# A change to a kernel

A Trainium2 kernel in raw Bass. Each change is traced through the code before it is run; then its result is given, and at the end why.

## The inputs

From the reference program:

~~~python
D_MODEL = 1024
BATCH = 1
SEQ = 1024
DEPTH = 1
HEAD_DIM = 64
D_ATTN = D_MODEL // 2
N_HEADS = D_ATTN // HEAD_DIM
DILATED_GROUPS = ((128, 1), (512, 4), (2048, 16))
N_GROUPS = len(DILATED_GROUPS)
N_QKV = 3 * N_GROUPS * N_HEADS * HEAD_DIM
D_HYENA = D_MODEL // 2
HYENA_ORDER = 2
FILTER_EMB = 33
FILTER_WIDTH = 64
DECAY_TARGET = 1e-2
FAST_DECAY_PCT = 0.3
SLOW_DECAY_PCT = 1.5
N_IN = N_QKV + D_ATTN + 3 * D_HYENA + D_HYENA + 2 * D_MODEL
DEEPNORM_ALPHA = (2 * DEPTH) ** 0.25
DEEPNORM_BETA = (8 * DEPTH) ** -0.25
LN_EPS = 1e-5
D_MIX = D_MODEL
SSM_WIDTH = D_MIX // 2
SSM_GROUP = 16
SSM_GROUPS = SSM_WIDTH // SSM_GROUP
SSM_STATE = 64
MLA_HEADS = 4
QK_NOPE = 128
QK_ROPE = 64
QK_DIM = QK_NOPE + QK_ROPE
V_HEAD = 128
MLA_WIDTH = MLA_HEADS * V_HEAD
Q_LORA = 256
KV_LORA = 128
PLE_DIM = 256
ROPE_THETA = 10000.0
Q_BLOCK = 128
RMS_EPS = 1e-6
DT_MIN = 1e-3
DT_MAX = 1e-1
MAX_POS_OFFSET = 4096
DEEPNORM_ALPHA_2 = (2 * DEPTH) ** 0.25
D_IN = sum(IN_SPLITS)
def setup_inputs(seed=0):
    out = dict(first_inputs(seed))
    for name, value in second_inputs(seed + 1).items():
        if name != "x":
            out[name + "_2"] = value
    return out
def setup_inputs(seed=0):
    import zlib
    import numpy as np
    out = dict(_drawn_inputs(seed))
    spreads = {}
    factors = {'b_ada': 4.304,
     'b_in': 5.459,
     'conv_b': 4.704,
     'filt_bias': 3.695,
     'b_out': 8.0,
     'ln_b': 5.656,
     'ln_emb_b_2': 2.901,
     'a_re_2': 64.0,
     'a_im_2': 64.0,
     'log_dt_2': 64.0,
     'b_re_2': 64.0,
     'b_im_2': 64.0,
     'c_re_2': 64.0,
     'c_im_2': 64.0,
     'w_glu_2': 7.655,
     'b_glu_2': 64.0,
     'q_norm_g_2': 8.0,
     'kv_norm_g_2': 8.0,
     'ln_b_2': 2.841}
    for name, (base, spread) in spreads.items():
        noise = np.random.default_rng([zlib.crc32(name.encode()), seed]).standard_normal(out[name].shape)
        drawn = base * np.exp(spread * noise) if base else spread * noise
        out[name] = __import__('jax').numpy.asarray(drawn.astype(out[name].dtype))
    for name, factor in factors.items():
        out[name] = (out[name] * factor).astype(out[name].dtype)
    return out
~~~

## The kernel

This version passes the check below. Parts that the changes do not touch are left out, as marked.

~~~python
import math
from contextlib import ExitStack
import numpy as np
import concourse.bass as bass
from concourse import mybir
fp32 = mybir.dt.float32
fp32r = mybir.dt.float32r
i32 = mybir.dt.int32
ALU = mybir.AluOpType
ACT = mybir.ActivationFunctionType
AX = mybir.AxisListType
P = 128
ARENA = 53200
S = 1024
D = 1024
KT = D // P
NT = S // P
HD = 64
CH = 512
# ... lines 20 to 50 left out
def shape_constants():
# ... lines 52 to 62 left out
    times = np.stack([-t[:, 0], -t[back, 0]])
    times[1, 0] = -1e4
# ... lines 65 to 73 left out
        same = np.abs(key[:, :P] - q)
# ... lines 75 to 80 left out
class Count:
    def __init__(self, sem):
        self.sem, self.n = sem, 0
    def by(self, ins):
        self.n += 1
        return ins.then_inc(self.sem, 1)
class Kernel:
    def __init__(self, nc, io):
        self.nc, self.io = nc, io
# ... lines 90 to 92 left out
        self.PS = self.ctx.enter_context(nc.psum_tensor("banks", [P, 8, 512], fp32))
# ... lines 94 to 99 left out
    def at(self, off, *dims):
        assert off + int(np.prod(dims)) <= ARENA, (off, dims)
        return self.shaped(self.A[:, off:off + int(np.prod(dims))], dims)
    def part(self, name, off, *dims):
# ... lines 104 to 128 left out
def bcast_rows(ap1d, n=P):
    return ap1d.partition_broadcast(n)
TILES = 10
IDENT = 0
# ... lines 133 to 135 left out
GATE = MODT + 16
# ... lines 137 to 140 left out
HT = 1408
# ... lines 142 to 145 left out
HT_HI = 42368
SLOT = [HT + 8192 + 4096 * i for i in range(8)]
assert SLOT[7] + 4096 == HT_HI
UB = HT_HI + 8192
MERGED, WRING = SLOT[5], SLOT[7]
# ... lines 151 to 155 left out
def reduced_sine_argument(nc, link, out, x, k, quarter=0.0, signal=None):
# ... lines 157 to 168 left out
def front(K):
    nc, io, PS = K.nc, K.io, K.PS
    flat = lambda banks: banks.rearrange("p a b -> p (a b)")
    tile = lambda slot, i, n=1: K.at(SLOT[slot] + CH * i, n * CH)
    def two(a, b):
        (sa, i), (sb, j) = a, b
        first, step = SLOT[sa] + CH * i, SLOT[sb] + CH * j - SLOT[sa] - CH * i
        assert step >= CH and first + 2 * step <= ARENA
        return K.A[:, first:first + 2 * step].rearrange("p (t c) -> p t c", t=2)[:, :, 0:CH]
    both = lambda slot, i: K.at(SLOT[slot] + CH * i, 2, CH)
# ... lines 179 to 194 stand in the diff
    assert o <= UB
    o = UB
    ub = K.at(o, S); o += S
    w4_late, delta, bias_late, tcol = K.at(o, CH), K.at(o + CH, CH), K.at(o + 2 * CH, CH), K.at(o + 3 * CH, 16)
# ... lines 199 to 205 stand in the diff
    pair_dest = [K.at(MERGED + S * t, S) for t in range(8)] + [K.at(V2, S), K.at(GAT, S)]
    w = io["w_in"][0].rearrange("(k p) n -> p k n", p=P)
    gate_rows = nc.dram_tensor("gate_rows", (1, D), fp32, kind="Internal").ap()
    spilled = nc.dram_tensor("filter_spectra", (2, P, 8 * CH), fp32, kind="Internal").ap()
    T_ALL = 16 + TILES
    X1, X2, GHY = 4, 8, 12
# ... lines 212 to 227 left out
    with ExitStack() as ctx:
        s = lambda n: K.sem("fr_" + n)
        zero_ready, row0_in, row1_in, small_in, gate_in, bias_in, filt_in, decay_in = (
            s(n) for n in ("zero", "row0_in", "row1_in", "small_in", "gate_in", "bias_in", "filt_in", "decay_in"))
        x_in, wada_in, mat_in, w_in = [s(f"x_in{i}") for i in range(4)], [s(f"wada_in{i}") for i in range(6)], [s(f"mat_in{n}") for n in range(8)], [s(f"w_in{b}") for b in range(2)]
# ... lines 233 to 241 stand in the diff
        y_ready = s("y")
        block = ctx.enter_context(nc.Block())
# ... lines 244 to 252 stand in the diff
            def load_matrix(name, l):
                sp.dma_start(mats[:, l, :], io[name][l]).then_inc(mat_in[l], 16)
            sp.dma_start(ident, io["ident"]).then_inc(row1_in, 16)
            sp.dma_start(posT[0:66, :], io["posT"]).then_inc(small_in, 16)
# ... lines 257 to 293 stand in the diff
            for l in range(8):
# ... lines 295 to 309 stand in the diff
            sp.dma_start(K.branches[1], K.at(SLOT[1], 4 * S)).then_inc(K.yhy_out, 16)
        @block.gpsimd
        def _(pool):
# ... lines 313 to 332 stand in the diff
            groups = ((f_ready, 0), (hs_ready, 0), (f_ready, 8), (hs_ready, 8), (z_taken, 0), (iv_ready, 0), (z_taken, 8), (iv_ready, 8))
# ... lines 334 to 338 left out
            def network(layer):
                if layer:
                    pe.wait_ge(fn_sin, layer)
                else:
                    pe.wait_ge(small_in, 16 * 7)
                n = 66 if layer == 0 else P
                src = posT if layer == 0 else hA
                for h in range(2):
                    last = nc.tensor.matmul(PS[:, h, :], wf[0:n, layer, :], src[0:n, h * 512:(h + 1) * 512], start=True, stop=True)
                last.then_inc(fn_mm, 1)
            def filter_rows(stage, t):
# ... lines 350 to 355 stand in the diff
                    last = nc.tensor.matmul(PS[:, 4 + 2 * (t % 2) + d, :], h3[HD * d:HD * d + HD, t * P:(t + 1) * P], w4[a][HD * d:HD * d + HD, :],
                                            start=True, stop=(d == 1 or t > 0))
# ... lines 358 to 373 stand in the diff
                pe.wait_ge(ready, done // 8 * 3 + LEAF_STEP[l])
                bank_free(g, l)
                ins = leaf_inputs(l, base, first)
# ... lines 377 to 381 left out
            def inverse(a, l):
# ... lines 383 to 385 left out
                H = spectrum(a, l)
# ... lines 387 to 397 left out
            def to_rows(T):
                pe.wait_ge(conv_done, T + 1)
# ... lines 400 to 407 stand in the diff
                    if T - 2 < X2:
                        pe.wait_ge(row_ready, T - 1)
                    elif T - 2 < GHY:
# ... lines 411 to 413 left out
                for h in range(2):
                    for k in range(KT):
                        if T == 0 and k % 2 == 0:
                            pe.wait_ge(h_rest, 4 * h + k // 2 + 1)
                        if h == 1 and k == 4 and 1 <= T <= X2:
# ... lines 419 to 507 stand in the diff
                    act.wait_ge(mod_done, 6)
                if stage == 1 and l == 0:
                    act.wait_ge(spill_out, 32)
                nc.scalar.copy(K.at(SLOT[1] + 2 * CH * l, 2 * CH), flat(PS[:, 4 + 2 * (l % 2):6 + 2 * (l % 2), :])).then_inc(hs_ready, 1)
            def round_weights(T):
                act.wait_ge(w_in[T % 2], 16 * (T // 2 + 1))
                nc.scalar.copy(w_parts[T % 2][0], w_slots[:, T % 2, :]).then_inc(w_hi, 1)
            def take_rows(T):
                act.wait_ge(t_done, T + 1)
                dst, c = (z_rows if T < X1 else x1_rows), T % 4
                if T == X1:
                    act.wait_ge(hs_mm, 16)
                for h in range(2):
                    last = nc.scalar.copy(dst[:, 4 * h:4 * h + 4, c * P:(c + 1) * P], PS[:, 2 * (T % 2) + h, :].rearrange("p (i c) -> p i c", c=P))
                last.then_inc(row_ready, 1)
# ... lines 523 to 529 stand in the diff
                bias = cols1[:, c:c + 1]
# ... lines 531 to 536 left out
                for h in range(2):
                    act.wait_ge(proj_mm, 2 * T + h + 1)
                    half = slice(h * 512, (h + 1) * 512)
                    src = PS[:, 2 * (T % 2) + h, :]
                    if T < GHY:
                        dst = ub if T < X2 else x2[:, T - X2, :]
# ... lines 543 to 545 left out
                    else:
                        t, dst = T - 16, pair_dest[T - 16][:, half]
                        if t in (1, 2, 4, 5, 7, 8):
                            src, dst = src.rearrange("p (n r) -> p r n", r=8), pair_dest[t].rearrange("p (r n) -> p r n", r=8)[:, :, 64 * h:64 * h + 64]
# ... lines 550 to 553 left out
            def take_inverse(a, l):
# ... lines 555 to 557 left out
                src, dst = PS[:, 4 + 2 * (l % 2):6 + 2 * (l % 2), :], inverse_tiles(l)
                if a == 0:
                    nc.scalar.copy(dst, src).then_inc(iv_ready, 1)
# ... lines 561 to 565 left out
            def network(layer):
                act.wait_ge(fn_arg, layer + 1)
                nc.scalar.activation(h3 if layer == 2 else hA, hA, ACT.Sin).then_inc(fn_sin, 1)
# ... lines 569 to 575 left out
            act.dma_start(rows[32:36, 1, :], io["b_glu_2"].rearrange("o (n p) -> (o n) p", p=P)).then_inc(row1_in, 16)
# ... lines 577 to 639 stand in the diff
            chain = Count(order)
            def link(ins, signal=None):
                signal = signal or chain
                signal.by(ins)
                dve.wait_ge(signal.sem, signal.n)
            arguments, rows_done, taken, products, convolved = Count(fn_arg), Count(f_ready), Count(z_taken), Count(prod), Count(conv_done)
            h_leaves, z_leaves = Count(hl_ready), Count(zl_ready)
            def axpy(out, a, scalar, b, op=ALU.add, signal=None):
                link(nc.vector.scalar_tensor_tensor(out, a, scalar, b, ALU.mult, op), signal)
# ... lines 649 to 651 left out
            def network(layer):
                dve.wait_ge(fn_mm, layer + 1)
                link(nc.vector.tensor_scalar(kk, flat(PS[:, 0:2, :]), mlpc[:, layer:layer + 1], mlpc[:, 3:4], ALU.add, ALU.mult))
# ... lines 655 to 668 stand in the diff
# ... lines 669 to 692 left out
            def convolve(T):
                dve.wait_ge(p_ready, T + 1)
                u = ub if T < X2 else x2[:, T - X2, :]
                src = flat(PS[:, 2 * (T % 2):2 * (T % 2) + 2, :])
                tap = lambda j: cols1[:, 72 + 12 * j + T:73 + 12 * j + T]
                link(nc.vector.tensor_tensor(u[:, 0:S:S - 1], u[:, 0:S:S - 1], edge[:, T, :], ALU.add))
                axpy(u[:, 1:S], src[:, 0:S - 1], tap(0), u[:, 1:S])
                axpy(u[:, 0:S - 1], src[:, 1:S], tap(2), u[:, 0:S - 1], ALU.add, convolved)
            def multiply(a, l):
                H = spectrum(a, l)
                hr, hi = H[:, 0, :], H[:, 1, :]
# ... lines 704 to 706 left out
                if a == 0 and l == 0:
                    dve.wait_ge(hs_ready, 16)
# ... lines 709 to 720 left out
            def recombine_cyclic(a):
# ... lines 722 to 727 left out
                even, odd, twist = two((4, 4), (4, 6)), two((4, 5), (4, 7)), two((4, 0), (6, 2))
                link(nc.vector.tensor_tensor(two((6, 4), (6, 6)), even, both(4, 2), ALU.subtract))
# ... lines 730 to 742 stand in the diff
                                      (tile(3, 4), tile(6, 0), tile(3, 1), ALU.add), (tile(6, 0), tile(3, 1), tile(6, 0), ALU.subtract)):
                    link(nc.vector.tensor_tensor(out, a, b, op))
                axpy(two((6, 3), (6, 7)), two((3, 4), (6, 0)), R2 * C8, two((4, 7), (6, 7)))
# ... lines 746 to 790 stand in the diff
            link(nc.vector.tensor_tensor(hyc, taps[1], b_hy, ALU.mult))
            link(nc.vector.tensor_tensor(hyc, hyc, cols1[:, 108:120], ALU.add))
# ... lines 793 to 817 stand in the diff
            cyclic(z_leaves)
            cyclic_b(z_leaves)
# ... lines 820 to 832 stand in the diff
            split_rows()
            cyclic(z_leaves)
            convolve(9)
# ... lines 836 to 845 left out
            for c in range(4):
                blocks = lambda v: v.rearrange("p (a b) -> p a b", b=P)
                yc = K.at(SLOT[6], 8, CH)[:, :, c * P:(c + 1) * P]
                dve.wait_ge(p_ready, GHY + c + 1)
# ... lines 850 to 867 left out
def dilated_attention(K):
    nc, io, PS = K.nc, K.io, K.PS
# ... lines 870 to 882 left out
    BIAS = V2 + S
    bias = K.at(BIAS, 2, 1536)
# ... lines 885 to 898 left out
    hT, cols1, ident = K.at(HT, KT, S), K.at(COLS1, N_COLS1), K.at(IDENT, P)
# ... lines 900 to 937 left out
    with ExitStack() as ctx:
# ... lines 939 to 950 left out
        def _(sp):
            def load(kind, T):
                if kind == "w":
                    if T >= TILES + 2:
                        sp.wait_ge(proj_mm, projected(T - 2))
                    c0 = tile_column(T) * P
                    sp.dma_start(w_slots[:, T % 2, :].rearrange("p (k n) -> p k n", n=P), w[:, :, c0:c0 + P]).then_inc(w_in[T % 2], 16)
# ... lines 958 to 962 left out
            for h in range(2):
                sp.dma_start(bias[:, h, :], io["dist"]).then_inc(dist_in, 16)
# ... lines 965 to 975 left out
            for k in range(KT):
                sp.dma_start(K.at(WOUT + k * D, D), wout[:, k, :]).then_inc(K.wout_in[k], 16)
            for n, v in enumerate((io["b_out"][0], io["ln_g"][0], io["ln_b"][0], io["ln_emb_g_2"], io["ln_emb_b_2"])):
                sp.dma_start(K.at(VECS + n * D, D), bcast_rows(v)).then_inc(K.vec_in, 16)
        @block.gpsimd
        def _(pool):
            def rest(kind, T):
                pool.wait_ge(w_hi, turn(kind, T))
                hi, lo = (w_parts if kind == "w" else wy_parts)[T % 2]
                raw = (w_slots if kind == "w" else wy_slots)[:, T % 2, :]
                nc.gpsimd.tensor_tensor(lo, raw, hi.bitcast(fp32), ALU.subtract).then_inc(w_rest, 1)
# ... lines 987 to 1008 left out
        def _(pe):
# ... lines 1010 to 1028 left out
            def scores(j, u):
                U = UNITS * j + u
# ... lines 1031 to 1055 left out
            def values(j, u):
                U = UNITS * j + u
# ... lines 1058 to 1128 left out
        def _(act):
            def round_weights(T):
                act.wait_ge(w_in[T % 2], 16 * ((T - TILES - 1) // 2 + 1))
                nc.scalar.copy(w_parts[T % 2][0], w_slots[:, T % 2, :]).then_inc(w_hi, 1)
# ... lines 1133 to 1153 left out
            def exponentials(j, u):
                U = UNITS * j + u
# ... lines 1156 to 1240 left out
        def _(dve):
            chain = Count(order)
            diff, weighed, outputs = Count(comb_d), Count(wts_ready), Count(y_ready)
            def link(ins, signal=chain):
                signal.by(ins)
                dve.wait_ge(signal.sem, signal.n)
            def take_scores(j, u):
                U = UNITS * j + u
# ... lines 1249 to 1264 left out
            def take_probabilities(j, u):
                U = UNITS * j + u
# ... lines 1267 to 1344 left out
        self.nc, self.dve, self.link, self.stat, self.var, self.std = nc, dve, link, stat, var_signal, std_sem
    def __call__(self, row, gamma, beta, final=None):
# ... lines 1347 to 1357 left out
    nc, io, PS = K.nc, K.io, K.PS
# ... lines 1359 to 1362 left out
    gate, merged, ident = K.at(GATE, D), K.at(MERGED, KT, S), K.at(IDENT, P)
# ... lines 1364 to 1368 left out
        x_in, mm, t_read, x_used, order = [s("x_in0"), s("x_in1")], s("mm"), s("t_read"), s("x_used"), s("order")
        var, std, row_ready, tr, tr_taken, gated = s("var"), s("std"), s("row"), s("tr"), s("tr_taken"), s("gated")
# ... lines 1371 to 1411 left out
            def take_columns(r):
                for g in range(2):
                    n = 2 * r + g
                    act.wait_ge(tr, n + 1)
                    nc.scalar.copy(x2T[:, 4 * g:4 * g + 4, r:S:8], PS[:, 4 + n % 4, :].rearrange("p (a b) -> p a b", b=P)).then_inc(tr_taken, 1)
# ... lines 1417 to 1426 left out
            def link(ins, signal=chain):
                signal.by(ins)
                dve.wait_ge(signal.sem, signal.n)
# ... lines 1430 to 1448 left out
TC = 8
NCH = S // TC
def s5_states(K):
    nc, io, PS = K.nc, K.io, K.PS
    ident, cols2, x2T = K.at(IDENT, P), K.at(COLS2, 64), K.at(X2T, KT, S)
# ... lines 1454 to 1458 left out
    M, U = K.at(S5M, 2, 16, P), K.at(S5U, 2, 16, P)
# ... lines 1460 to 1479 left out
    K.x2_rows = nc.dram_tensor("x2_rows", (P, NT * D), fp32, kind="Internal").ap()
# ... lines 1481 to 1619 left out
            def link(ins, signal=chain):
                signal.by(ins)
                dve.wait_ge(signal.sem, signal.n)
# ... lines 1623 to 1753 left out
    nc, io, PS = K.nc, K.io, K.PS
    ident, cols2, x2T = K.at(IDENT, P), K.at(COLS2, 64), K.at(X2T, KT, S)
# ... lines 1756 to 1782 left out
        rows_ready, l_tr, l_taken, sig_used = s("rows"), s("l_tr"), s("l_taken"), s("sig_used")
# ... lines 1784 to 1850 left out
            def round_weights(T):
                act.wait_ge(w_in[T % 2], 16 * (T // 2 + 1))
                nc.scalar.copy(w_parts[T % 2][0], w_slots[:, T % 2, :]).then_inc(w_hi, 1)
# ... lines 1854 to 1857 left out
            def take_projection(n):
                T, h = n // 2, n % 2
                if h == 0 and 1 <= T < 7:
                    round_weights(T + 1)
                act.wait_ge(proj_mm, n + 1)
                dst = (ysT if T < 4 else gmT)[:, T % 4, h * 512:(h + 1) * 512]
                nc.scalar.activation(dst, PS[:, 4 + h, :], ACT.Silu).then_inc(proj_ready, 1)
# ... lines 1865 to 1888 left out
            def link(ins, signal=chain):
                signal.by(ins)
                dve.wait_ge(signal.sem, signal.n)
# ... lines 1892 to 1933 left out
    nc, io, PS = K.nc, K.io, K.PS
    ident = K.at(IDENT, P)
# ... lines 1936 to 2071 left out
            def link(ins, signal=chain):
                signal.by(ins)
                dve.wait_ge(signal.sem, signal.n)
# ... lines 2075 to 2124 left out
    nc, io, PS = K.nc, K.io, K.PS
    ident = K.at(IDENT, P)
# ... lines 2127 to 2145 left out
        p_tr, p_taken, mix, u_ready, ut, u_hi, u_rest, pg, pp, sig, pp_used, var, std, row_ready = (s(n) for n in (
            "p_tr", "p_taken", "mix", "u", "ut", "u_hi", "u_rest", "pg", "pp", "sig", "pp_used", "var", "std", "row"))
# ... lines 2148 to 2254 left out
            def link(ins, signal=chain):
                signal.by(ins)
                dve.wait_ge(signal.sem, signal.n)
# ... lines 2258 to 2288 left out
    K = Kernel(nc, io)
# ... lines 2290 to 2309 left out
    arrays, io = {}, {}
# ... lines 2311 to 2313 left out
        io[name] = nc.dram_tensor(f"in_{name}", a.shape, mybir.dt.from_np(a.dtype), kind="ExternalInput").ap()
# ... lines 2315 to 2318 left out
~~~

## The check

Each version is built for the chip and then run in the instruction-level simulator with its race detector on. The run must end, and the outputs must be finite and agree with the reference within bounds. A version can fail by a data race, a semaphore race, a deadlock, NaN or inf, wrong values, a read of memory that it has not written, or a refusal by the build. The simulator fills memory that was never written with NaN and refuses most reads of bytes that still belong to an earlier tile.

## Change 1, to the kernel above

~~~diff
--- before.py
+++ after.py
@@ -179,16 +179,15 @@
     ident, cols1, cols2, modT, gate = K.at(IDENT, P), K.at(COLS1, N_COLS1), K.at(COLS2, 64), K.at(MODT, 16), K.at(GATE, D)
     mlpc, hyc, edge, mcol, one = K.at(MLPC, 4), K.at(HYC, 12), K.at(HYC + 12, 12, 2), K.at(MCOL, 1), K.at(ONE, 1)
     hT = K.at(HT, KT, S)
-    wada = [K.at(place, KT, 512) for place in (SLOT[3], SLOT[4], HT, HT + 4096, SLOT[1], SLOT[2])]
+    wada = [K.at(place, KT, 512) for place in (SLOT[3], SLOT[4], SLOT[1], SLOT[2], SLOT[1], SLOT[2])]
     mats = K.at(SLOT[0], 8, 512)
     posT, hA, kk = (K.at(SLOT[5] + S * n, S) for n in range(3))
-    xr = K.at(SLOT[6], NT, D)
+    xr = [K.at(SLOT[6], 4, D), K.at(SLOT[0], 4, D)]
     late = K.at(SLOT[5] + 4 * CH, 2, 2, CH)
-    gate_row, gate_bias = K.at(SLOT[5] + 4 * CH, D), K.at(SLOT[5] + 6 * CH, D)
+    gate_row, gate_bias = K.at(SLOT[5] + 4 * CH, CH), K.at(SLOT[5] + 6 * CH, D)
     o = HT_HI
-    mod = K.at(o, 2 * D); o += 2 * D
-    early = K.at(o, 4, 2, CH); o += 8 * CH
-    w4_first, bias_first = K.at(o, CH), K.at(o + CH, CH); o += 2 * CH
+    mod = K.at(o, D); o += D
+    w4_first, bias_first = K.at(SLOT[5], CH), K.at(SLOT[5] + CH, CH)
     wf = K.at(o, 3, P); o += 3 * P
     rows = K.at(o, 2, P); o += 2 * P
     stats, mv, rstd, nmr = K.at(o, NT, 12), K.at(o + 96, NT, 2), K.at(o + 112, NT), K.at(o + 120, NT); o += 128
@@ -199,7 +198,7 @@
     w4, bias_rows, h3 = [w4_late, w4_first], [bias_late, bias_first], gate
     z_rows, x1_rows = K.at(SLOT[6], NT, CH), K.at(SLOT[5], NT, CH)
     x2 = K.at(SLOT[1], 4, S)
-    ghy = [K.at(UB, S)] + [K.at(SLOT[0] + S * n, S) for n in range(3)]
+    ghy = [K.at(UB, S), K.at(UB + S, S), K.at(SLOT[0], S), K.at(SLOT[0] + S, S)]
     w_slots = K.at(WRING, 2, KT * P)
     w_parts = K.w_parts = [(K.part(f"fr_w{j}_hi", WRING + (2 + j) * KT * P, KT * P), K.part(f"fr_w{j}_rest", WRING + j * KT * P, KT * P)) for j in range(2)]
     K.h_parts = [(K.part(f"h{c}_hi", HT_HI + 2 * S * c, 2, S), K.part(f"h{c}_rest", HT + 2 * S * c, 2, S)) for c in range(KT // 2)]
@@ -233,9 +232,9 @@
         spill_out, h1_in = s("spill_out"), s("h1_in")
         order, rows_tr, rows_ready = s("order"), s("rows_tr"), s("rows_ready")
         fn_mm, fn_arg, fn_sin = s("fn_mm"), s("fn_arg"), s("fn_sin")
-        var, std, nmr_ready, norm_d, norm_a = s("var"), s("std"), s("nmr"), s("norm_d"), s("norm_a")
+        var, std, nmr_ready, norm_a = s("var"), s("std"), s("nmr"), s("norm_a")
         mod_done, mod_taken, col_done, modT_ready, gate_out, hyc_ready = s("mod_done"), s("mod_taken"), s("col"), s("modT"), s("gate_out"), s("hyc")
-        tr_done, hT_ready, h_hi, h_rest = s("tr"), s("hT"), s("h_hi"), s("h_rest")
+        tr_done, xt_taken, hT_ready, h_hi, h_rest = s("tr"), s("xt"), s("hT"), s("h_hi"), s("h_rest")
         f_mm, dec_ready, f_ready, hl_ready, hs_mm, hs_ready = s("f_mm"), s("dec"), s("f_ready"), s("hl"), s("hs_mm"), s("hs")
         zl_ready, zs_mm, z_taken, prod, iv_mm, iv_ready, z1_ready = s("zl"), s("zs_mm"), s("z_taken"), s("prod"), s("iv_mm"), s("iv"), s("z1")
         w_hi, w_rest, proj_mm, p_ready, conv_done, t_done, row_ready = s("w_hi"), s("w_rest"), s("proj"), s("p"), s("conv"), s("t"), s("row")
@@ -244,9 +243,7 @@
         @block.sync
         def _(sp):
             def load_w(T):
-                if T < 2:
-                    sp.wait_ge(tr_done, 16)
-                else:
+                if T >= 2:
                     sp.wait_ge(proj_mm, 2 * (T - 1))
                 c0 = tile_column(T) * P
                 sp.dma_start(w_slots[:, T % 2, :].rearrange("p (k n) -> p k n", n=P), w[:, :, c0:c0 + P]).then_inc(w_in[T % 2], 16)
@@ -257,37 +254,40 @@
             sp.wait_ge(zero_ready, 1)
             sp.dma_start(wf[0:33, 0, 0:HD], io["filt_w1"][0]).then_inc(small_in, 16)
             sp.dma_start(wf[33:66, 0, HD:P], io["filt_w1"][0]).then_inc(small_in, 16)
-            sp.dma_start(delta, bcast_rows(io["deltas"])).then_inc(decay_in, 16)
-            sp.dma_start(tcol, io["times"]).then_inc(decay_in, 16)
-            for i in range(4):
-                sp.dma_start(xr[:, 2 * i:2 * i + 2, :], io["x"][0, 2 * i * P:(2 * i + 2) * P, :].rearrange("(a p) n -> p a n", p=P)).then_inc(x_in[i], 16)
             for n, name in ((1, "filt_w2"), (2, "filt_w3")):
                 for d in range(2):
                     sp.dma_start(wf[HD * d:HD * d + HD, n, HD * d:HD * d + HD], io[name][0]).then_inc(small_in, 16)
+            for i in range(4):
+                sp.dma_start(xr[i // 2][:, i % 2 * 2:i % 2 * 2 + 2, :], io["x"][0, 2 * i * P:(2 * i + 2) * P, :].rearrange("(a p) n -> p a n", p=P)).then_inc(x_in[i], 16)
             sp.dma_start(rows[0:72, 0, :], io["b_in"].rearrange("o (n p) -> (o n) p", p=P)).then_inc(row0_in, 16)
             sp.dma_start(rows[72:108, 0, :], io["conv_w"].rearrange("o t (n p) -> (o t n) p", p=P)).then_inc(row0_in, 16)
             sp.dma_start(rows[108:120, 0, :], io["conv_b"].rearrange("o (n p) -> (o n) p", p=P)).then_inc(row0_in, 16)
-            for a in (1, 0):
+            sp.dma_start(delta, bcast_rows(io["deltas"])).then_inc(decay_in, 16)
+            sp.dma_start(tcol, io["times"]).then_inc(decay_in, 16)
+            load_w(0)
+            load_w(1)
+            def load_filter(a):
                 for d in range(2):
                     c0 = a * 1024 + d * CH
                     sp.dma_start(w4[a][HD * d:HD * d + HD, :], io["filt_w4"][0, :, c0:c0 + CH]).then_inc(filt_in, 16)
                 sp.dma_start(bias_rows[a][0:1, :], io["filt_bias"][0, a:a + 1, :]).then_inc(filt_in, 16)
+            load_filter(0)
+            sp.wait_ge(fn_sin, 3)
+            sp.dma_start(gate_bias[0:1, :], io["b_ada"][0:1, 2 * D:3 * D]).then_inc(bias_in, 16)
+            load_filter(1)
+            sp.wait_ge(tr_done, 16)
             for l in range(8):
                 load_matrix("fwd", l)
-            load_w(0)
-            load_w(1)
-            sp.wait_ge(f_ready, 8)
-            sp.dma_start(gate_bias[0:1, :], io["b_ada"][0:1, 2 * D:3 * D]).then_inc(bias_in, 16)
             load_w(2)
             sp.wait_ge(mod_taken, 6)
-            sp.dma_start(gate_rows, gate_row[0:1, :]).then_inc(gate_out, 16)
-            for T in range(3, 6):
+            for e in range(2):
+                sp.dma_start(gate_rows[0:1, e * CH:(e + 1) * CH], gate_row[64 * e:64 * e + 1, :]).then_inc(gate_out, 16)
+            for T in range(3, 8):
                 load_w(T)
-            sp.wait_ge(gate_out, 16)
+            sp.wait_ge(gate_out, 32)
             sp.wait_ge(f_ready, 16)
             sp.dma_start(gate, bcast_rows(gate_rows[0])).then_inc(gate_in, 16)
-            for T in range(6, 8):
-                load_w(T)
+            load_w(8)
             for l in range(8):
                 sp.wait_ge(zs_mm, l + 1)
                 load_matrix("inv", l)
@@ -295,15 +295,16 @@
                 sp.wait_ge(iv_mm, l + 1)
                 load_matrix("fwd", l)
             sp.dma_start(K.at(SLOT[2], 8 * CH), spilled[0]).then_inc(h1_in, 16)
-            for T in range(8, 13):
+            for T in range(9, 13):
                 load_w(T)
             sp.wait_ge(z1_ready, 1)
             sp.dma_start(K.at(SLOT[5], 8 * CH), spilled[1]).then_inc(h1_in, 16)
             load_w(13)
+            load_w(14)
             for l in range(8):
                 sp.wait_ge(zs_mm, 8 + l + 1)
                 load_matrix("inv", l)
-            for T in range(14, T_ALL + 1):
+            for T in range(15, T_ALL + 1):
                 load_w(T)
             sp.wait_ge(gate_in, 16)
             sp.wait_ge(y_ready, 4)
@@ -313,20 +314,25 @@
             nc.gpsimd.memset(rows[:, :, :], 0.0)
             nc.gpsimd.memset(wf[:, :, :], 0.0).then_inc(zero_ready, 1)
             wa = io["w_ada"][0].rearrange("(k p) n -> p k n", p=P)
-            for i in range(6):
+            def load_chunk(i):
                 pool.dma_start(wada[i], wa[:, :, i * 512:(i + 1) * 512]).then_inc(wada_in[i], 16)
+            for i in range(4):
+                load_chunk(i)
             def rest(T):
                 hi, lo = w_parts[T % 2]
                 pool.wait_ge(w_hi, T + 1)
                 nc.gpsimd.tensor_tensor(lo, w_slots[:, T % 2, :], hi.bitcast(fp32), ALU.subtract).then_inc(w_rest, 1)
             rest(0)
             rest(1)
-            pool.wait_ge(hs_ready, 4)
-            pool.dma_start(spilled[0], K.at(SLOT[1], 8 * CH)).then_inc(spill_out, 16)
-            rest(2)
-            pool.wait_ge(hs_ready, 8)
-            pool.dma_start(spilled[1], K.at(SLOT[2], 8 * CH)).then_inc(spill_out, 16)
-            for T in range(3, T_ALL + 1):
+            pool.wait_ge(mod_done, 4)
+            load_chunk(4)
+            load_chunk(5)
+            for T in range(2, 5):
+                rest(T)
+            for n in range(2):
+                pool.wait_ge(hs_ready, 4 * (n + 1))
+                pool.dma_start(spilled[n], K.at(SLOT[1 + n], 8 * CH)).then_inc(spill_out, 16)
+            for T in range(5, T_ALL + 1):
                 rest(T)
         @block.tensor
         def _(pe):
@@ -350,6 +356,7 @@
                 g, a = 2 * stage, 1 - stage
                 if stage == 0 and t == 0:
                     pe.wait_ge(fn_sin, 3)
+                    pe.wait_ge(xt_taken, 16)
                     pe.wait_ge(filt_in, 16 * 6)
                 bank_free(g, t)
                 for d in range(2):
@@ -358,16 +365,31 @@
                 if t == 0:
                     last = nc.tensor.matmul(PS[:, 4, :], ident[0:1, :], bias_rows[a][0:1, :], start=False, stop=True)
                 last.then_inc(f_mm, 1)
-            def modulation(i):
-                pe.wait_ge(wada_in[i], 16)
-                if i >= 2:
-                    pe.wait_ge(mod_taken, i - 1)
-                if i >= 4:
+            def modulation(pair):
+                chunks = [2 * pair, 2 * pair + 1]
+                for i in chunks:
+                    pe.wait_ge(wada_in[i], 16)
+                if pair:
+                    pe.wait_ge(mod_taken, 2 * pair)
+                if pair == 2:
+                    pe.wait_ge(modT_ready, 1)
                     pe.wait_ge(bias_in, 16)
-                    nc.tensor.matmul(PS[0:1, 2 + i % 2, :], one[0:1, 0:1], gate_bias[0:1, (i - 4) * 512:(i - 3) * 512], start=True, stop=False)
+                    for e in range(2):
+                        nc.tensor.matmul(PS[64 * e:64 * e + 1, 2 + e, :], one[0:1, 0:1], gate_bias[0:1, e * 512:(e + 1) * 512], start=True, stop=False)
                 for k in range(KT):
-                    last = nc.tensor.matmul(PS[0:1, 2 + i % 2, :], cols2[:, 39 + k:40 + k], wada[i][:, k, :], start=(k == 0 and i < 4), stop=(k == KT - 1))
-                last.then_inc(mod_done, 1)
+                    for e, i in enumerate(chunks):
+                        last = nc.tensor.matmul(PS[64 * e:64 * e + 1, 2 + e, :], cols2[:, 39 + k:40 + k], wada[i][:, k, :],
+                                                start=(k == 0 and pair < 2), stop=(k == KT - 1))
+                        if k == KT - 1:
+                            last.then_inc(mod_done, 1)
+            def x_columns(h):
+                pe.wait_ge(norm_a, 4 * (h + 1))
+                for n in range(8 * h, 8 * h + 8):
+                    if n >= 3:
+                        pe.wait_ge(xt_taken, n - 2)
+                    for i in range(4):
+                        last = nc.tensor.transpose(PS[:, 4 + n % 3, i * P:(i + 1) * P], xr[h][:, i, n % 8 * P:(n % 8 + 1) * P], ident)
+                    last.then_inc(tr_done, 1)
             def forward(g, l, base, first, ready, mm, loads):
                 done = groups[g][1]
                 pe.wait_ge(mat_in[l], 16 * loads)
@@ -400,8 +422,10 @@
                 for i in range(NT):
                     last = nc.tensor.transpose(PS[:, 2 * (T % 2) + i // 4, i % 4 * P:(i % 4 + 1) * P], ub[:, i * P:(i + 1) * P], ident)
                 last.then_inc(t_done, 1)
-            def project(T, rows_too=False):
+            def project(T, filter_stage=None):
                 pe.wait_ge(w_rest, T + 1)
+                if T == 0:
+                    pe.wait_ge(fn_arg, 3)
                 if T == 1:
                     pe.wait_ge(mod_taken, 6)
                 if T >= 2:
@@ -419,89 +443,86 @@
                             to_rows(T - 1)
                         last = split_product(nc, PS[:, 2 * (T % 2) + h, :], tuple(v[:, k * P:(k + 1) * P] for v in w_parts[T % 2]),
                                              tuple(v[:, k % 2, h * 512:(h + 1) * 512] for v in K.h_parts[k // 2]), k == 0, k == KT - 1)
-                        if rows_too and h == 0:
-                            filter_rows(1, k)
+                        if filter_stage is not None and h == 0:
+                            filter_rows(filter_stage, k)
                     last.then_inc(proj_mm, 1)
             pe.wait_ge(row1_in, 16 * 16)
             nc.tensor.transpose(PS[:, 7, 128:256], rows[:, 1, :], ident).then_inc(rows_tr, 1)
             pe.wait_ge(rows_ready, 1)
             network(0)
+            network(1)
             modulation(0)
-            network(1)
-            modulation(1)
+            x_columns(0)
             pe.wait_ge(row0_in, 16 * 3)
             nc.tensor.transpose(PS[:, 7, 0:128], rows[:, 0, :], ident).then_inc(rows_tr, 1)
             network(2)
-            modulation(2)
-            modulation(3)
-            pe.wait_ge(rows_ready, 2)
-            filter_rows(0, 0)
-            filter_rows(0, 1)
+            modulation(1)
             pe.wait_ge(mod_taken, 4)
             for k in range(16):
-                last = nc.tensor.matmul(PS[:, 0, k:k + 1], mod[0:1, k * P:(k + 1) * P], one[0:1, 0:1], start=True, stop=True)
+                e, c0 = k // 4 % 2, k // 8 * 512 + k % 4 * P
+                last = nc.tensor.matmul(PS[:, 2, k:k + 1], mod[64 * e:64 * e + 1, c0:c0 + P], one[64 * e:64 * e + 1, 0:1], start=True, stop=True)
             last.then_inc(col_done, 1)
-            for t in range(2, 8):
-                filter_rows(0, t)
-            pe.wait_ge(norm_d, 4)
-            pe.wait_ge(norm_a, 4)
-            for n in range(16):
-                k, h = n // 2, n % 2
-                if n >= 4:
-                    pe.wait_ge(hT_ready, n - 3)
-                elif n == 3:
-                    pe.wait_ge(modT_ready, 1)
-                for i in range(4):
-                    last = nc.tensor.transpose(PS[:, (n + 1) % 4, i * P:(i + 1) * P], xr[:, 4 * h + i, k * P:(k + 1) * P], ident)
-                last.then_inc(tr_done, 1)
-            pe.wait_ge(hT_ready, 16)
+            x_columns(1)
             project(0)
-            modulation(4)
-            modulation(5)
-            for l in range(4):
+            modulation(2)
+            project(1, 0)
+            project(2)
+            project(3)
+            for l in range(8):
                 forward(1, l, 3, 5, hl_ready, hs_mm, 1)
-            project(1)
-            for l in range(4, 8):
-                forward(1, l, 3, 5, hl_ready, hs_mm, 1)
-            project(2, True)
-            project(3)
-            project(4)
+            project(4, 1)
+            project(5)
             for l in range(8):
                 forward(3, l, 3, 5, hl_ready, hs_mm, 1)
-            project(5)
+            project(6)
             for l in range(8):
                 forward(4, l, 6, 3, zl_ready, zs_mm, 1)
             for l in range(8):
                 inverse(0, l)
-            for T in range(6, GHY):
+            for T in range(7, GHY + 1):
                 project(T)
             for l in range(8):
                 forward(6, l, 6, 3, zl_ready, zs_mm, 3)
-            project(GHY)
+            project(GHY + 1)
             for l in range(8):
                 inverse(1, l)
-            for T in range(GHY + 1, T_ALL):
+            for T in range(GHY + 2, T_ALL):
                 project(T)
         @block.scalar
         def _(act):
             def decays(stage, t):
-                n = 8 * stage + t
-                if n >= 6:
-                    act.wait_ge(f_ready, n - 1)
-                if n == 8:
-                    act.wait_ge(gate_out, 16)
-                dst = early[:, t] if n < 4 else late[:, t % 2]
+                if stage and t >= 2:
+                    act.wait_ge(f_ready, 7 + t)
+                if stage == 0 and t == 0:
+                    act.wait_ge(decay_in, 32)
+                    act.wait_ge(mod_done, 2)
+                if stage and t == 0:
+                    act.wait_ge(gate_out, 32)
+                dst = late[:, t % 2] if stage else two((3, t), (4, t))
                 for d in range(2):
                     last = nc.scalar.activation(dst[:, d, :], delta, ACT.Exp, scale=tcol[:, 8 * d + t:8 * d + t + 1])
                 last.then_inc(dec_ready, 1)
             def normalise(i):
-                nc.scalar.activation(xr[:, i, :], xr[:, i, :], ACT.Identity, bias=nmr[:, i:i + 1], scale=rstd[:, i:i + 1]).then_inc(norm_a, 1)
-            def modulation_row(i):
-                act.wait_ge(mod_done, i + 1)
-                dst = mod[0:1, i * 512:(i + 1) * 512] if i < 4 else gate_row[0:1, (i - 4) * 512:(i - 3) * 512]
-                if i == 4:
-                    act.wait_ge(f_ready, 8)
-                nc.scalar.copy(dst, PS[0:1, 2 + i % 2, :]).then_inc(mod_taken, 1)
+                nc.scalar.activation(xr[i // 4][:, i % 4, :], xr[i // 4][:, i % 4, :], ACT.Identity, bias=nmr[:, i:i + 1], scale=rstd[:, i:i + 1]).then_inc(norm_a, 1)
+            def modulation_rows(pair):
+                act.wait_ge(mod_done, 2 * pair + 2)
+                for e in range(2):
+                    dst = mod[64 * e:64 * e + 1, pair * 512:(pair + 1) * 512] if pair < 2 else gate_row[64 * e:64 * e + 1, :]
+                    nc.scalar.copy(dst, PS[64 * e:64 * e + 1, 2 + e, :]).then_inc(mod_taken, 1)
+            def deviations(h):
+                act.wait_ge(var, h + 1)
+                nc.scalar.activation(rstd[:, 4 * h:4 * h + 4], mv[:, 4 * h:4 * h + 4, 1], ACT.Sqrt).then_inc(std, 1)
+                act.wait_ge(nmr_ready, h + 1)
+                for i in range(4 * h, 4 * h + 4):
+                    normalise(i)
+            def take_columns(n):
+                act.wait_ge(tr_done, n + 1)
+                nc.scalar.copy(hT[:, n % 8, n // 8 * 512:(n // 8 + 1) * 512], PS[:, 4 + n % 3, :]).then_inc(xt_taken, 1)
+            def round_h(h):
+                for c in range(4):
+                    half = slice(h * 512, (h + 1) * 512)
+                    act.wait_ge(hT_ready, 4 * h + c + 1)
+                    nc.scalar.copy(K.h_parts[c][0][:, :, half], hT[:, 2 * c:2 * c + 2, half]).then_inc(h_hi, 1)
             def take_spectrum(stage, l):
                 act.wait_ge(hs_mm, 8 * stage + l + 1)
                 if stage == 0 and l == 0:
@@ -523,7 +544,7 @@
             def take_projection(T):
                 if T >= 1:
                     round_weights(T + 1)
-                if T == 2:
+                if T == 4:
                     for t in range(2, NT):
                         decays(1, t)
                 c = tile_column(T)
@@ -577,63 +598,49 @@
             act.dma_start(rows[36:38, 1, :], io["q_norm_g_2"].rearrange("o (n p) -> (o n) p", p=P)).then_inc(row1_in, 16)
             act.dma_start(rows[38:39, 1, :], io["kv_norm_g_2"]).then_inc(row1_in, 16)
             act.dma_start(rows[47:63, 1, :], io["b_ada"][:, 0:2 * D].rearrange("o (n p) -> (o n) p", p=P)).then_inc(row1_in, 16)
-            act.wait_ge(decay_in, 32)
-            for t in range(4):
+            network(0)
+            deviations(0)
+            modulation_rows(0)
+            for n in range(4):
+                take_columns(n)
+            network(1)
+            for n in range(4, 8):
+                take_columns(n)
+            decays(0, 0)
+            decays(0, 1)
+            deviations(1)
+            round_weights(0)
+            modulation_rows(1)
+            network(2)
+            round_weights(1)
+            for n in range(8, 16):
+                take_columns(n)
+            round_h(0)
+            round_h(1)
+            take_projection(0)
+            for t in range(2, 5):
                 decays(0, t)
-            network(0)
-            modulation_row(0)
-            network(1)
-            modulation_row(1)
-            network(2)
-            modulation_row(2)
-            modulation_row(3)
-            act.wait_ge(var, 1)
-            nc.scalar.activation(rstd, mv[:, :, 1], ACT.Sqrt).then_inc(std, 1)
-            decays(0, 4)
-            decays(0, 5)
-            act.wait_ge(nmr_ready, 1)
-            normalise(4)
-            normalise(5)
-            normalise(6)
-            decays(0, 6)
-            normalise(7)
-            decays(0, 7)
-            act.wait_ge(modT_ready, 1)
-            for n in range(16):
-                k, h = n // 2, n % 2
-                act.wait_ge(tr_done, n + 1)
-                nc.scalar.activation(hT[:, k, h * 512:(h + 1) * 512], PS[:, (n + 1) % 4, :], ACT.Identity,
-                                     bias=modT[:, k:k + 1], scale=modT[:, 8 + k:9 + k]).then_inc(hT_ready, 1)
-            act.wait_ge(hT_ready, 16)
-            act.wait_ge(f_ready, 8)
-            round_weights(0)
-            for h in range(2):
-                for c in range(4):
-                    half = slice(h * 512, (h + 1) * 512)
-                    nc.scalar.copy(K.h_parts[c][0][:, :, half], hT[:, 2 * c:2 * c + 2, half]).then_inc(h_hi, 1)
-            round_weights(1)
-            take_projection(0)
-            modulation_row(4)
-            modulation_row(5)
-            for l in range(4):
-                take_spectrum(0, l)
-            take_projection(1)
-            for l in range(4, 8):
+            modulation_rows(2)
+            for t in range(5, NT):
+                decays(0, t)
+            for T in range(1, 4):
+                take_projection(T)
+            for l in range(8):
                 take_spectrum(0, l)
             decays(1, 0)
             decays(1, 1)
-            for T in range(2, 5):
-                take_projection(T)
+            take_projection(4)
+            take_projection(5)
             for l in range(8):
                 take_spectrum(1, l)
-            take_projection(5)
+            take_projection(6)
             for l in range(8):
                 take_inverse(0, l)
-            for T in range(6, GHY + 1):
+            for T in range(7, GHY + 2):
                 take_projection(T)
             for l in range(8):
                 take_inverse(1, l)
-            for T in range(GHY + 1, T_ALL):
+            for T in range(GHY + 2, T_ALL):
                 take_projection(T)
         @block.vector
         def _(dve):
@@ -655,14 +662,23 @@
                 reduced_sine_argument(nc, link, hA, kk, posT, signal=arguments)
             def statistics(i):
                 dve.wait_ge(x_in[i // 2], 16)
-                nc.vector.bn_stats(stats[:, i, 0:6], xr[:, i, 0:512])
-                link(nc.vector.bn_stats(stats[:, i, 6:12], xr[:, i, 512:1024]))
+                nc.vector.bn_stats(stats[:, i, 0:6], xr[i // 4][:, i % 4, 0:512])
+                link(nc.vector.bn_stats(stats[:, i, 6:12], xr[i // 4][:, i % 4, 512:1024]))
+            def variances(h):
+                for i in range(4 * h, 4 * h + 4):
+                    link(nc.vector.bn_aggr(mv[:, i, :], stats[:, i, :]))
+                link(nc.vector.tensor_scalar(mv[:, 4 * h:4 * h + 4, 1], mv[:, 4 * h:4 * h + 4, 1], 1e-5, None, ALU.add), variance)
+            def reciprocals(h):
+                part = slice(4 * h, 4 * h + 4)
+                dve.wait_ge(std, h + 1)
+                link(nc.vector.reciprocal(rstd[:, part], rstd[:, part]))
+                axpy(nmr[:, part], mv[:, part, 0], -1.0, rstd[:, part], ALU.mult, factors)
             def filter_rows(stage, t):
                 dve.wait_ge(f_mm, 8 * stage + t + 1)
                 dve.wait_ge(dec_ready, 8 * stage + t + 1)
-                if t == 0:
-                    dve.wait_ge(*((hs_mm, 8) if stage else (mod_done, 2)))
-                dec = early[:, t] if stage == 0 and t < 4 else late[:, t % 2]
+                if stage and t == 0:
+                    dve.wait_ge(hs_mm, 8)
+                dec = late[:, t % 2] if stage else two((3, t), (4, t))
                 link(nc.vector.tensor_tensor(two((3, t), (4, t)), PS[:, 4 + 2 * (t % 2):6 + 2 * (t % 2), :], dec, ALU.mult), rows_done)
             def fold_filter(stage):
                 total_and_difference(tile(3, 0, 8), tile(4, 0, 8))
@@ -730,13 +746,15 @@
                 link(nc.vector.tensor_tensor(even, even, both(4, 2), ALU.add))
                 axpy(two((6, 5), (6, 7)), twist, -R2, odd)
                 axpy(odd, twist, R2, odd)
-            def recombine_negacyclic(a):
+            def recombine_negacyclic(a, between=None):
                 dve.wait_ge(iv_ready, 8 * a + 8)
                 total_and_difference(tile(3, 0, 4), tile(3, 4, 4))
                 dr, di = two((3, 0), (3, 2)), two((3, 1), (3, 3))
                 axpy(both(6, 0), di, T8, dr)
                 axpy(di, dr, -T8, di)
                 total_and_difference(tile(3, 4, 2), tile(3, 6, 2))
+                if between:
+                    convolve(between)
                 for out, a, b, op in ((tile(3, 0), tile(6, 0), tile(3, 3), ALU.add), (tile(6, 0), tile(6, 0), tile(3, 3), ALU.subtract),
                                       (tile(3, 2), tile(3, 1), tile(6, 1), ALU.subtract), (tile(3, 1), tile(3, 1), tile(6, 1), ALU.add),
                                       (tile(3, 3), tile(3, 4), tile(3, 5), ALU.add), (tile(3, 5), tile(3, 5), tile(3, 4), ALU.subtract),
@@ -746,45 +764,41 @@
                 link(nc.vector.tensor_tensor(two((6, 0), (6, 4)), both(3, 6), two((4, 4), (6, 4)), ALU.add))
                 axpy(two((6, 1), (6, 5)), two((3, 0), (3, 2)), C8, two((4, 5), (6, 5)))
                 axpy(two((6, 2), (6, 6)), two((3, 3), (3, 5)), R2, two((4, 6), (6, 6)))
-            def h_rests(h):
-                for c in range(4):
-                    hi, lo = K.h_parts[c]
-                    half = slice(h * 512, (h + 1) * 512)
-                    dve.wait_ge(h_hi, 4 * h + c + 1)
-                    nc.vector.tensor_tensor(lo[:, :, half], hT[:, 2 * c:2 * c + 2, half], hi[:, :, half].bitcast(fp32), ALU.subtract).then_inc(h_rest, 1)
+            def modulate(n):
+                h, c = n // 4, n % 4
+                for k in range(2 * c, 2 * c + 2):
+                    v = hT[:, k, h * 512:(h + 1) * 512]
+                    ins = nc.vector.tensor_scalar(v, v, modT[:, 8 + k:9 + k], modT[:, k:k + 1], ALU.mult, ALU.add)
+                ins.then_inc(hT_ready, 1)
+            def rest_of_h(n):
+                h, c = n // 4, n % 4
+                hi, lo = K.h_parts[c]
+                half = slice(h * 512, (h + 1) * 512)
+                dve.wait_ge(h_hi, n + 1)
+                nc.vector.tensor_tensor(lo[:, :, half], hT[:, 2 * c:2 * c + 2, half], hi[:, :, half].bitcast(fp32), ALU.subtract).then_inc(h_rest, 1)
+            variance, factors = Count(var), Count(nmr_ready)
             ready = Count(rows_ready)
             nc.vector.memset(one, 1.0)
             dve.wait_ge(rows_tr, 1)
             nc.vector.tensor_copy(mlpc, PS[:, 7, 191:195])
             link(nc.vector.tensor_copy(cols2, PS[:, 7, 128:192]), ready)
-            network(0)
             statistics(0)
             statistics(1)
+            network(0)
+            statistics(2)
+            statistics(3)
+            variances(0)
+            statistics(4)
+            statistics(5)
+            reciprocals(0)
             network(1)
-            for i in range(2, 5):
-                statistics(i)
-            network(2)
-            for i in range(5, 8):
-                statistics(i)
-            for i in range(NT):
-                link(nc.vector.bn_aggr(mv[:, i, :], stats[:, i, :]))
-            link(nc.vector.tensor_scalar(mv[:, :, 1], mv[:, :, 1], 1e-5, None, ALU.add), Count(var))
+            statistics(6)
+            statistics(7)
+            variances(1)
             dve.wait_ge(rows_tr, 2)
             link(nc.vector.tensor_copy(cols1, PS[:, 7, 0:N_COLS1]), ready)
-            dve.wait_ge(std, 1)
-            link(nc.vector.reciprocal(rstd, rstd))
-            axpy(nmr, mv[:, :, 0], -1.0, rstd, ALU.mult, Count(nmr_ready))
-            for i in range(4):
-                nc.vector.tensor_scalar(xr[:, i, :], xr[:, i, :], mv[:, i, 0:1], rstd[:, i:i + 1], ALU.subtract, ALU.mult).then_inc(norm_d, 1)
-            filter_rows(0, 0)
-            filter_rows(0, 1)
-            dve.wait_ge(col_done, 1)
-            link(nc.vector.tensor_tensor(modT, PS[:, 0, 0:16], cols2[:, 47:63], ALU.add))
-            link(nc.vector.tensor_scalar(modT[:, 8:16], modT[:, 8:16], 1.0, None, ALU.add), Count(modT_ready))
-            for t in range(2, NT):
-                filter_rows(0, t)
-            fold_filter(0)
-            h_rests(0)
+            reciprocals(1)
+            network(2)
             b_hy, taps = cols1[:, COL_HY // P:COL_HY // P + 12], [cols1[:, 72 + 12 * j:84 + 12 * j] for j in range(3)]
             axpy(edge[:, :, 0], taps[0], -1.0, b_hy, ALU.mult)
             axpy(edge[:, :, 1], taps[2], -1.0, b_hy, ALU.mult)
@@ -793,25 +807,39 @@
             link(nc.vector.tensor_tensor(hyc, hyc, edge[:, :, 0], ALU.subtract))
             link(nc.vector.tensor_tensor(hyc, hyc, edge[:, :, 1], ALU.subtract), Count(hyc_ready))
             link(nc.vector.tensor_scalar(mcol, ident[:, 0:1], 1.0, None, ALU.subtract))
-            h_rests(1)
+            dve.wait_ge(col_done, 1)
+            link(nc.vector.tensor_tensor(modT, PS[:, 2, 0:16], cols2[:, 47:63], ALU.add))
+            link(nc.vector.tensor_scalar(modT[:, 8:16], modT[:, 8:16], 1.0, None, ALU.add), Count(modT_ready))
+            dve.wait_ge(xt_taken, 8)
+            modulate(0)
+            for n in range(1, 8):
+                if n == 4:
+                    dve.wait_ge(xt_taken, 16)
+                modulate(n)
+                rest_of_h(n - 1)
+            rest_of_h(7)
+            convolve(0)
+            for t in range(NT):
+                filter_rows(0, t)
+            convolve(1)
+            fold_filter(0)
+            convolve(2)
             total_and_difference(tile(4, 0, 4), tile(4, 4, 4))
             cyclic(h_leaves)
             cyclic_b(h_leaves)
             negacyclic(3)
             negacyclic_leaves(3, 5, h_leaves)
-            convolve(0)
-            convolve(1)
+            convolve(3)
             for t in range(NT):
                 filter_rows(1, t)
+            convolve(4)
             fold_filter(1)
-            convolve(2)
             total_and_difference(tile(4, 0, 4), tile(4, 4, 4))
             cyclic(h_leaves)
             cyclic_b(h_leaves)
-            convolve(3)
             negacyclic(3)
+            convolve(5)
             negacyclic_leaves(3, 5, h_leaves)
-            convolve(4)
             dve.wait_ge(row_ready, 4)
             dve.wait_ge(hs_mm, 12)
             split_rows()
@@ -820,13 +848,11 @@
             negacyclic(6)
             dve.wait_ge(hs_mm, 16)
             negacyclic_leaves(6, 3, z_leaves)
-            convolve(5)
+            convolve(6)
             for l in range(8):
                 multiply(0, l)
             recombine_cyclic(0)
-            convolve(6)
-            recombine_negacyclic(0)
-            convolve(7)
+            recombine_negacyclic(0, 7)
             dve.wait_ge(row_ready, 8)
             link(nc.vector.tensor_tensor(tile(6, 0, 8), tile(6, 0, 8), tile(5, 0, 8), ALU.mult), Count(z1_ready))
             convolve(8)
~~~

### Trace

1. The diff, hunk by hunk.
- Layout: `wada` chunks 2..5 go to SLOT[1], SLOT[2], SLOT[1], SLOT[2]. `xr` is split over SLOT[6] and SLOT[0], `gate_row` shrinks to 512, `mod` to 1024, `w4_first` and `bias_first` move to SLOT[5], `early` goes.
- `ghy[1]` moves to UB+S, `ghy[2:4]` to SLOT[0].
- Semaphores: `norm_d` is removed, `xt_taken` added.
- SP: weight loads 0 and 1 are early, matrices wait `tr_done` 16, `gate_out` reaches 32, load_w ranges shift.
- Pool: chunks 4 and 5 wait `mod_done` 4. The spills come after rest(4).
- PE: paired modulation on partitions 0/64 of banks 2/3, `x_columns` on banks 4..6, and stage 0 and 1 filters inside project(1) and project(4). project(5) now precedes `forward(3, ...)`.
- ACT: plain column copies, split deviations, and take_projection(5) before the stage 1 spectra.
- DVE: `modulate`, `rest_of_h`, convolves moved earlier, `between` in the negacyclic recombination.

2. Addresses. HT = 1408, so SLOT[0] = 9600, SLOT[5] = 30080, SLOT[6] = 34176, SLOT[7] = WRING = 38272, HT_HI = 42368, UB = 50560. `xr[0]` ends at 38272, so early weights do not touch it. `xr[1]` shares 9600..13696 with `mats`; `sp.wait_ge(tr_done, 16)` precedes the matrix loads. `ghy[1]` is 51584..52608, over `w4_late` and `delta`, inside 53200. It is written at T=13, long after the filters.

3. Is `wada` reused too soon? Chunks 4 and 5 wait `mod_done` 4, meaning both earlier pairs were read. Stage 0 decays write slots 3 and 4 after `act.wait_ge(mod_done, 2)`, covering chunks 0 and 1. `take_spectrum(0, 0)` waits `mod_done` 6 before writing SLOT[1].

4. SLOT[5]. `posT` is 30080..31104, `hA` follows to 32128, `kk` to 33152, `gate_bias` to 34176. `w4_first` is loaded after `fn_sin` 3, past all uses of `posT`. `gate_row` overlaps `kk`; ACT writes it after its own `fn_arg` 3. Stage 1 decays wait `gate_out` 32, two DMAs of 16.

5. HT_HI. `mod` ends 43392, `wf` 43776, `rows` 44032, the statistics 44160. `round_h` overwrites them only from `hT_ready` 1, which DVE raises after `col_done`, network(2) and `rows_tr` 2. ACT's reads of `nmr` precede `norm_a` 8, which PE met before `tr_done` 16.

6. Modulation mapping. For k=5: chunk 1, e=1, c0=128, so `mod[64:65, 128:256]`. For k=15: e=1, c0=512+384. Correct. Matmuls k=3 and k=4 come from rows 0 and 64, both into bank 2. The Trainium skill's PSUM page says different row tiles must not access one bank at the same time. No wait separates them; whether the simulator reports that is not shown, so this remains a hazard.

7. Bank 7 loses `pe.wait_ge(rows_ready, 2)`. The first filter write there is in project(1), after project(0) met `h_rest` 1, which DVE raises after the `cols1` copy. Ordered.

8. Column copies. n=3 waits `xt_taken` 1 and reuses bank 4; n=15 waits 13 and reuses bank 4, last held by n=12. `modulate(0)` waits 8 and `modulate(4)` waits 16. `rest_of_h(n)` waits `h_hi` n+1, so the in-place rest follows ACT's read. Scale is `modT[:, 8+k]` and shift `modT[:, k]`, as in the old activation.

9. Startup. PE passes network(0), network(1) and modulation(0), then needs `norm_a` 4. ACT supplies it from `var` 1 and `nmr_ready` 1, produced before DVE's network(1). ACT copies 0..7 before deviations(1), so PE finishes x_columns(0) and transposes `rows[:, 0, :]`; DVE gets `rows_tr` 2 and reaches reciprocals(1). No cycle there.

10. Middle. project(1, 0) needs `mod_taken` 6, which follows modulation(2) already issued. load_w(4) waits `proj_mm` 6 and feeds round_weights(4) in take_projection(3). Pool's rest(5) follows `hs_ready` 8, supplied before take_projection(4). decays(1, 2) waits `f_ready` 9, which DVE raises from the filter matmuls in project(4). These move.

11. Now T=5. The old ACT order was take_spectrum(1, 0..7), then take_projection(5). The new order is `take_projection(4)`, `take_projection(5)`, then take_spectrum(1, l). PE likewise runs project(5) before `forward(3, l, 3, 5, hl_ready, hs_mm, 1)`. Which waits used to rely on the old order? `take_rows` is unchanged: `if T == X1: act.wait_ge(hs_mm, 16)` with X1 = 4. That protects x1_rows at SLOT[5], which the stage 1 leaves use.

12. Where is take_rows(4) called? The call line is among those left out of take_projection. The printed lines narrow it. project(5) contains to_rows(4), by `if h == 1 and k == 4 and 1 <= T <= X2`, and that transposes the single `ub`. take_projection(5) writes the same `ub` and must wait for `t_done` 5, the wait with which take_rows(4) begins. The fitting call is take_rows(T-1) inside take_projection(T).

13. Following that placement, ACT in take_projection(5) waits `hs_mm` 16. The count is 8 after stage 0; 16 needs all eight matmul groups of `forward(3, ...)`. DVE's order is negacyclic(3), `convolve(5)`, `negacyclic_leaves(3, 5, h_leaves)`. convolve(5) waits `p_ready` 6, raised by take_projection(5). The negacyclic leaves feed `hl_ready`, without which forward(3) cannot finish. Hence ACT waits on PE, PE on DVE, DVE on ACT.

14. Does a call after `p_ready` escape? forward(3, l) alternates two bank pairs, and its group entry is `(hs_ready, 8)`. Later leaves need take_spectrum(1, ...), which ACT issues only after take_projection(5). The cycle remains. Only a call deferred into or past the stage 1 spectra could escape.

15. Tail. project(13) before inverse(1, l) writes UB+S rather than SLOT[0], so the inverse matrices survive. convolve(7) inside the recombination writes only `ub`.

16. Ranking. Steps 11 to 14 give a cycle on every schedule, provided take_rows(4) belongs to take_projection(5), as the reuse of `ub` indicates. The row-tile sharing of bank 2 in step 6 would come earlier but may go unreported. The forecast is a deadlock around `hs_mm` 16, with the unseen call line as the main uncertainty.

Verdict before the run: it deadlocks (chance of passing: 27 in 100).

### Result

The version failed with a data race.

~~~text
PsumBankConflict: PSUM bank conflict (core 0): PE WRITE(banks) and the earlier PE WRITE(banks) both use PSUM bank 2, partitions 0-31, and nothing orders them: the earlier instruction is PE instruction #76 and engine PE is only synchronized with PE instructions through #72. PSUM collision: two Tensor Engine matmuls from different row tiles (stationary operands at SBUF partitions 0 and 64, tiling mode 32x128) write the same PSUM bank quadrant (partitions 0-127 and 0-127) without ordering. The PE array runs different row tiles of one tiling mode concurrently; on trn2 this is NRT error 1004 (PSUM_COLLISION) at 4 or more fp32 columns per matmul and silently wrong sums at 1-2 columns.
Prior Instruction I-375 :  PE Matmult out=[dt.float32@banks_set+1027:[[4096, 128], [1, 1]]] in=[dt.float32@arena_set+1405:[[53200, 1], [1, 1]], dt.float32@arena_set+42752:[[53200, 1], [1, 128]]] start_tensor_calc=True stop_tensor_calc=True tile_size=(32, 128) tile_position=(0, 0) 
Current Instruction I-376 :  PE Matmult out=[dt.float32@banks_set+1028:[[4096, 128], [1, 1]]] in=[dt.float32@arena_set+3406205:[[53200, 1], [1, 1]], dt.float32@arena_set+3447168:[[53200, 1], [1, 128]]] start_tensor_calc=True stop_tensor_calc=True tile_size=(32, 128) tile_position=(64, 0) 
~~~

## Trying a fix

Step 6 found it: I-375 is k=3 from row tile 0, I-376 k=4 from row tile 64, both in bank 2 (columns 1027, 1028). The fix gives each row tile its own bank. Steps 11 to 14 name a likely deadlock behind it, also mended.

~~~diff
--- before.py
+++ after.py
@@ -461,5 +461,5 @@
             for k in range(16):
                 e, c0 = k // 4 % 2, k // 8 * 512 + k % 4 * P
-                last = nc.tensor.matmul(PS[:, 2, k:k + 1], mod[64 * e:64 * e + 1, c0:c0 + P], one[64 * e:64 * e + 1, 0:1], start=True, stop=True)
+                last = nc.tensor.matmul(PS[:, 2 + e, k:k + 1], mod[64 * e:64 * e + 1, c0:c0 + P], one[64 * e:64 * e + 1, 0:1], start=True, stop=True)
             last.then_inc(col_done, 1)
             x_columns(1)
@@ -631,7 +631,7 @@
             decays(1, 1)
             take_projection(4)
-            take_projection(5)
             for l in range(8):
                 take_spectrum(1, l)
+            take_projection(5)
             take_projection(6)
             for l in range(8):
@@ -809,5 +809,7 @@
             link(nc.vector.tensor_scalar(mcol, ident[:, 0:1], 1.0, None, ALU.subtract))
             dve.wait_ge(col_done, 1)
-            link(nc.vector.tensor_tensor(modT, PS[:, 2, 0:16], cols2[:, 47:63], ALU.add))
+            for e in range(2):
+                chunk = lambda v: v.rearrange("p (a c) -> p a c", c=8)[:, :, 4 * e:4 * e + 4]
+                link(nc.vector.tensor_tensor(chunk(modT), chunk(PS[:, 2 + e, 0:16]), chunk(cols2[:, 47:63]), ALU.add))
             link(nc.vector.tensor_scalar(modT[:, 8:16], modT[:, 8:16], 1.0, None, ALU.add), Count(modT_ready))
             dve.wait_ge(xt_taken, 8)
@@ -839,5 +841,4 @@
             cyclic_b(h_leaves)
             negacyclic(3)
-            convolve(5)
             negacyclic_leaves(3, 5, h_leaves)
             dve.wait_ge(row_ready, 4)
@@ -849,4 +850,5 @@
             dve.wait_ge(hs_mm, 16)
             negacyclic_leaves(6, 3, z_leaves)
+            convolve(5)
             convolve(6)
             for l in range(8):
~~~

Row 0 now writes only bank 2 and row 64 only bank 3. `mod_taken` 4 frees both banks, and `modT_ready` follows both Vector reads. `take_projection(5)` now follows the stage 1 spectra, and `convolve(5)` follows the leaves, so `hs_mm` 16 can arrive; project(5) stays early. The likely `take_rows(4)` call rests on a left-out line. Startup and slot reuse have not run beyond the first fault, so another race may remain. Chance of passing: 66 in 100.

The patched version passed the check.

The pass confirms that one bank per row tile removes the reported collision; the patched version was not run on a chip. This cures it without an added wait on PE, and project(5) stays early. The patch gives up running `take_projection(5)` and `convolve(5)` before the stage 1 spectra and leaves. That part rests on the left-out call of `take_rows(4)` and was not tested alone, so the deadlock is unproven. No other printed place needs the mend.

## Why change 1 failed

The deciding rule is in the message and on the Trainium skill's PSUM page: different row tiles may not access one bank at the same time, and software must keep them apart. Before the change every source was `mod[0:1, ...]`, a single row tile, so queue order was enough.

A chip would be harmed too: each matmul has one fp32 column, for which both sources give silently wrong sums rather than error 1004.

The trace in hindsight. Step 6 reached the fault but closed with "whether the simulator reports that is not shown, so this remains a hazard", and step 16 ranked it below the deadlock because it "may go unreported". The assumption was that the check might ignore a rule that the step had just cited. Step 16 itself placed the collision earlier, and no condition in the loop keeps it from being issued. The printed `filter_rows` shows the care needed: its `h3[HD * d:...]` operands at partitions 0 and 64 write banks `4 + 2 * (t % 2) + d`, one per row tile.

The deadlock of steps 11 to 14 never showed in a run, and the patched version removed its order together with the collision. Printed lines support the inferred call. Before the change, project(2, True) first waited for `row_ready` 1, while ACT at T=2 ran `decays(1, t)`, whose wait for `f_ready` 9 needs that same project(2). So `take_rows(0)` had to run by T=1, one tile behind. If T=4 follows the same pattern, the cycle is likely real, but later.

To carry over. When the operands of matmuls start in different row tiles, such as partitions 0 and 64 here, list the output bank and quadrants of each matmul: two row tiles of one tiling mode that write one bank and quadrant with no ordering are a collision even at different columns. A rule violation met early and on every schedule outranks a later cycle that rests on an inferred call.
